# A change to a kernel

A Trainium2 kernel in raw Bass. Each change is traced through the code before it is run; then its result is given, and at the end why.

## The inputs

From the reference program:

~~~python
D_MODEL = 1024
BATCH = 1
SEQ = 128
DEPTH = 1
DEC_BATCH = 1
DEC_SEQ = 1024
PAST_LEN = 128
GRID_W = 64
HEAD_DIM = 64
ATTN_WIDTH = D_MODEL // 2
N_HEADS = ATTN_WIDTH // HEAD_DIM
N_KV_HEADS = max(N_HEADS // 4, 1)
Q_PER_KV = N_HEADS // N_KV_HEADS
KV_WIDTH = N_KV_HEADS * HEAD_DIM
CONV_WIDTH = D_MODEL - ATTN_WIDTH
CONV_K = 3
WINDOW = 128
BLOCK = 128
ROPE_BASE = 10000.0
AXIS_DIM = HEAD_DIM // 2
N_FREQ = AXIS_DIM // 2
N_GROUPS = 4
EXPERTS_PER_GROUP = 8
N_EXPERTS = N_GROUPS * EXPERTS_PER_GROUP
TOP_K = 2
D_EXPERT = D_MODEL // 4
IN_WIDTH = ATTN_WIDTH + 2 * KV_WIDTH + 3 * CONV_WIDTH
EPS = 1e-6
NEG = -1e30
SCALE = HEAD_DIM ** -0.5
kernel_name = "hybrid_swa_shortconv_hmoe_diffusion_step"
_drawn_inputs = setup_inputs
def setup_inputs(seed: int = 0) -> dict:
    key = jax.random.key(seed)
    ks = jax.random.split(key, 32)
    f32 = jnp.float32
    def nrm(k, shape, scale):
        return jax.random.normal(k, shape, f32) * scale
    L, D = DEPTH, D_MODEL
    return {
        "x_prompt": nrm(ks[0], (BATCH, SEQ, D), 1.0),
        "x_sample": nrm(ks[1], (DEC_BATCH, DEC_SEQ, D), 1.0),
        "cache_k": nrm(ks[2], (DEC_BATCH, DEPTH, PAST_LEN, N_KV_HEADS, HEAD_DIM), 1.0),
        "cache_v": nrm(ks[3], (DEC_BATCH, DEPTH, PAST_LEN, N_KV_HEADS, HEAD_DIM), 1.0),
        "c": nrm(ks[4], (DEC_BATCH, D), 1.0),
        "c_ctx": nrm(ks[5], (D,), 1.0),
        "w_mod": nrm(ks[6], (L, D, 6 * D), 0.5 * D ** -0.5),
        "b_mod": nrm(ks[7], (L, 6 * D), 0.02),
        "norm1_g": 1.0 + nrm(ks[8], (L, D), 0.02),
        "w_in": nrm(ks[9], (L, D, IN_WIDTH), D ** -0.5),
        "conv_w": nrm(ks[10], (L, CONV_K, CONV_WIDTH), CONV_K ** -0.5),
        "conv_b": nrm(ks[11], (L, CONV_WIDTH), 0.02),
        "sink": nrm(ks[12], (L, N_HEADS), 0.5),
        "attn_out_g": 1.0 + nrm(ks[13], (L, ATTN_WIDTH), 0.02),
        "conv_out_g": 1.0 + nrm(ks[14], (L, CONV_WIDTH), 0.02),
        "w_o": nrm(ks[15], (L, ATTN_WIDTH + CONV_WIDTH, D), (ATTN_WIDTH + CONV_WIDTH) ** -0.5),
        "norm2_g": 1.0 + nrm(ks[16], (L, D), 0.02),
        "w_coarse": nrm(ks[17], (L, D, N_GROUPS), D ** -0.5),
        "b_coarse": nrm(ks[18], (L, N_GROUPS), 0.01),
        "w_fine": nrm(ks[19], (L, D, N_EXPERTS), D ** -0.5),
        "b_fine": nrm(ks[20], (L, N_EXPERTS), 0.01),
        "w_gate": nrm(ks[21], (L, N_EXPERTS, D, D_EXPERT), D ** -0.5),
        "w_up": nrm(ks[22], (L, N_EXPERTS, D, D_EXPERT), D ** -0.5),
        "w_down": nrm(ks[23], (L, N_EXPERTS, D_EXPERT, D), D_EXPERT ** -0.5),
        "final_g": 1.0 + nrm(ks[24], (D,), 0.02),
    }
def setup_inputs(seed=0):
    import zlib
    import numpy as np
    out = dict(_drawn_inputs(seed))
    spreads = {}
    factors = {'norm1_g': 3.063,
     'conv_b': 8.0,
     'sink': 64.0,
     'attn_out_g': 8.0,
     'conv_out_g': 5.815,
     'norm2_g': 3.738,
     'b_coarse': 6.193,
     'b_fine': 8.0,
     'final_g': 8.106,
     'cache_k': 8.0,
     'cache_v': 8.0}
    for name, (base, spread) in spreads.items():
        noise = np.random.default_rng([zlib.crc32(name.encode()), seed]).standard_normal(out[name].shape)
        drawn = base * np.exp(spread * noise) if base else spread * noise
        out[name] = __import__('jax').numpy.asarray(drawn.astype(out[name].dtype))
    for name, factor in factors.items():
        out[name] = (out[name] * factor).astype(out[name].dtype)
    return out
~~~

## The kernel

This version passes the check below. Parts that the changes do not touch are left out, as marked.

~~~python
import concourse.bass as bass
from concourse import mybir
from contextlib import ExitStack
import numpy as np
P = 128
D = 1024
KD = D // P
N_LAT, N_CTX = 1024, 128
T = N_LAT + N_CTX
NT = T // P
NB = N_LAT // P
HD = 64
KV = 2
QG = 4
H = KV * QG
CG = 4
GROUPS, PER_GROUP = 4, 8
NE = GROUPS * PER_GROUP
TOPK = 2
FE = 256
NROUTE = GROUPS + NE
IN_CHUNKS = 3 * CG + QG + 2
MODS = 12
TG = 3
TGN = T // TG
EPS = 1e-6
NEG = -1e30
SCALE = HD ** -0.5
BIG = 1 << 20
ROUNDS = T // P
KBLK = NB + 3
CTXBLK = NB + 2
def build(nc, a):
    F32, F32R = mybir.dt.float32, mybir.dt.float32r
    I32, U32 = mybir.dt.int32, mybir.dt.uint32
    ACT, ALU = mybir.ActivationFunctionType, mybir.AluOpType
    AX = mybir.AxisListType.X
    ds = bass.ds
    root = ExitStack()
    def allocator(stack, side="left"):
        def sb(name, shape, dt=F32):
            return stack.enter_context(nc.sbuf_tensor(name, shape, dt, side=side))
        return sb
    def sem(name):
        return root.enter_context(nc.semaphore(name))
    class Chain:
        def __init__(self, eng, name):
            self.eng, self.sem, self.count = eng, sem(name), 0
        def link(self, ins):
            ins.then_inc(self.sem, 1)
            self.count = self.count + 1
            self.eng.wait_ge(self.sem, self.count)
    def spread(ap, n):
        return ap.unsqueeze(2).to_broadcast([ap.shape[0], ap.shape[1], n])
    def at(ap, start, n):
        return ap[:, start:start + n] if isinstance(start, int) else ap[:, ds(start, n)]
    def raw(ap):
        return ap.bitcast(F32)
    h2_rows = nc.dram_tensor("h2_rows", (T, D), F32, kind="Internal").ap()
    y_rows = nc.dram_tensor("y_rows", (T + P, D), F32, kind="Internal").ap()
    with root:
        sb = allocator(root)
        PS = root.enter_context(nc.psum_tensor("PS", [P, 8, 512], F32))
        ident = sb("ident", [P, P])
        consts = sb("consts", [P, 32])
        norm1_col, conv_w, conv_b, out_g = (consts[:, 0:8], consts[:, 8:20], consts[:, 20:24],
                                            consts[:, 24:32])
        selrow = sb("selrow", [P, 2, P])
        modG2 = sb("modG2", [P, D])
        logits = sb("logits", [P, NT, NROUTE])
        before = sb("before", [P, P])
        row_id = sb("row_id", [P, NT + 1])
        slot_id = sb("slot_id", [P, P])
        er = sb("er", [P, 2, NE])
        ones = sb("ones", [P, P])
        eps_col = sb("eps_col", [P, 1])
        chain = Chain(None, "s_chain")
        s_const = sem("s_const")
        s_ident = sem("s_ident")
        s_fill = sem("s_fill")
        stack24 = ExitStack()
        sb24 = allocator(stack24)
        cat = sb24("cat", [P, KD, T])
        stack_mod = ExitStack()
        modB = allocator(stack_mod)("modB", [P, 3 * D])
        def mod_dst(s):
            order = (s - 4) * 512
            return modB[:, order:order + 512] if s < 10 else modG2[:, order - 3072:order - 2560]
        stack12 = ExitStack()
        sb12 = allocator(stack12)
        h_hi = sb12("h_hi", [P, KD, T], F32R)
        with ExitStack() as st:
            xs = allocator(st)("xs", [P, NT, D])
        h_lo = sb12("h_lo", [P, KD, T], F32R)
        c_pad = sb12("c_pad", [P, KD, 32])
        wm = sb12("wm", [P, KD, 512])
        s_mod_bias = sem("s_mod_bias")
        s_cvec = sem("s_cvec")
        s_cpad = sem("s_cpad")
        s_xload = [sem(f"s_xload{i}") for i in range(3)]
        s_wm = [sem(f"s_wm{i}") for i in range(3)]
        s_gemv = sem("s_gemv")
        s_modp = sem("s_modp")
        s_mcol = sem("s_mcol")
        s_s1 = sem("s_s1")
        s_std = sem("s_std")
        s_sq = sem("s_sq")
        s_rs = sem("s_rs")
        s_xn = sem("s_xn")
        s_xT = sem("s_xT")
        s_kept = sem("s_kept")
        s_hm = sem("s_hm")
        s_hhi = sem("s_hhi")
        s_hlo = sem("s_hlo")
        with ExitStack() as st:
            sb1 = allocator(st)
            modA = sb1("modA", [P, 2 * D])
            wms = [wm, sb1("wm2", [P, KD, 512]), sb1("wm3", [P, KD, 512])]
            selcol = sb1("selcol", [P, 2])
            craw = sb1("craw", [P, KD, 2])
            s1 = sb1("s1", [P, 2, KD])
            sh1 = sb1("sh1", [P, 2, KD])
            xn = [sb1(f"xn{i}", [P, D]) for i in range(2)]
            sqj = sb1("sqj", [P, D])
            ssq = [sb1(f"ssq{i}", [P, 2]) for i in range(2)]
            with nc.Block() as block:
                @block.sync
                def _(sp):
                    sp.dma_start(craw[:], a["cvec"]).then_inc(s_cvec, 16)
                    sp.dma_start(ident[:], a["ident"]).then_inc(s_ident, 16)
                    sp.dma_start(consts[:, 0:32], a["percol"]).then_inc(s_const, 16)
                    sp.dma_start(selcol[:], a["selcol"]).then_inc(s_const, 16)
                    sp.dma_start(selrow[:], a["selrow"]).then_inc(s_const, 16)
                    for s in range(4):
                        if s == 1:
                            sp.wait_ge(s_fill, 6)
                            sp.dma_start(modA[0:2, :], a["b_mod"][:, 0:2 * D]).then_inc(s_mod_bias, 16)
                            sp.dma_start(modB[0:2, :], a["b_mod"][:, 2 * D:5 * D]).then_inc(s_mod_bias, 16)
                            sp.dma_start(modG2[0:2, :], a["b_mod"][:, 5 * D:]).then_inc(s_mod_bias, 16)
                        if s >= 3:
                            sp.wait_ge(s_gemv, s - 2)
                        sp.dma_start(wms[s % 3][:], a["w_mod"][s]).then_inc(s_wm[s % 3], 16)
                @block.scalar
                def _(act):
                    for part, size in enumerate([2, 3, 4]):
                        first = [0, 2, 5][part]
                        act.dma_start(xs[:, first:first + size, :],
                                      a["x_all"][first * P:(first + size) * P, :].rearrange(
                                          "(t p) n -> p t n", p=P)).then_inc(s_xload[part], 16)
                    act.wait_ge(s_cvec, 16)
                    act.wait_ge(s_fill, 2)
                    act.activation(c_pad[:, :, 0:2], craw[:], ACT.Silu).then_inc(s_cpad, 1)
                    def square(t):
                        b = t % 2
                        act.wait_ge(s_xload[0 if t < 2 else 1 if t < 5 else 2], 16)
                        if t >= 2:
                            act.wait_ge(s_xn, t - 1)
                        act.activation(sqj[:], xs[:, t, :], ACT.Square,
                                       accum_out=ssq[b][:, 0:1]).then_inc(s_sq, 1)
                        act.wait_ge(s_sq, t + 1)
                        act.activation(ssq[b][:, 1:2], ssq[b][:, 0:1], ACT.Sqrt, bias=eps_col[:],
                                       scale=1.0 / D).then_inc(s_std, 1)
                    square(0)
                    square(1)
                    for t in range(NT):
                        act.wait_ge(s_xT, t + 1)
                        act.activation(cat[:, :, t * P:(t + 1) * P], PS[:, 2 * (t % 2):2 * (t % 2) + 2,
                                       :].rearrange("p a (k t) -> p (a k) t", k=4), ACT.Copy
                                       ).then_inc(s_kept, 1)
                        if t + 2 < NT:
                            square(t + 2)
                    for k in range(KD):
                        act.wait_ge(s_hm, 2 * k + 2)
                        act.activation(h_hi[:, k, :], cat[:, k, :], ACT.Copy).then_inc(s_hhi, 1)
                @block.vector
                def _(dve):
                    dve.memset(c_pad[:], 0.0).then_inc(s_fill, 1)
                    dve.memset(eps_col[:], EPS).then_inc(s_fill, 1)
                    dve.memset(ones[:], 1.0).then_inc(s_fill, 1)
                    dve.memset(modA[:], 0.0).then_inc(s_fill, 1)
                    dve.memset(modB[:], 0.0).then_inc(s_fill, 1)
                    dve.memset(modG2[:], 0.0).then_inc(s_fill, 1)
                    def norm(t):
                        b = t % 2
                        dve.wait_ge(s_std, t + 1)
                        dve.reciprocal(ssq[b][:, 0:1], ssq[b][:, 1:2]).then_inc(s_rs, 1)
                        dve.wait_ge(s_rs, t + 1)
                        if t >= 2:
                            dve.wait_ge(s_xT, t - 1)
                        dve.tensor_scalar(xn[b][:], xs[:, t, :], ssq[b][:, 0:1], None,
                                          ALU.mult).then_inc(s_xn, 1)
                    for t in range(4):
                        norm(t)
                    dve.wait_ge(s_mod_bias, 48)
                    for s in range(4):
                        dve.wait_ge(s_gemv, s + 1)
                        dve.tensor_tensor(modA[:, s * 512:s * 512 + 512], PS[:, 4 + s % 2, :],
                                          modA[:, s * 512:s * 512 + 512], ALU.add).then_inc(s_modp, 1)
                        for t in range(2 * s + 4, min(2 * s + 6, NT)):
                            norm(t)
                    dve.wait_ge(s_const, 48)
                    dve.wait_ge(s_mcol, 1)
                    mcol = PS[:, 6, 0:32].rearrange("p (k c) -> p c k", c=2)
                    for c in range(2):
                        dve.scalar_tensor_tensor(s1[:, c, :], mcol[:, c, 8:16], 1.0, norm1_col,
                                                 ALU.add, ALU.mult).then_inc(s_s1, 1)
                        dve.tensor_copy(sh1[:, c, :], mcol[:, c, 0:8]).then_inc(s_s1, 1)
                    for k in range(KD):
                        dve.wait_ge(s_hhi, k + 1)
                        dve.tensor_tensor(h_lo[:, k, :], cat[:, k, :], raw(h_hi[:, k, :]),
                                          ALU.subtract).then_inc(s_hlo, 1)
                @block.gpsimd
                def _(pool):
                    pool.wait_ge(s_s1, 4)
                    pool.wait_ge(s_kept, NT)
                    for k in range(KD):
                        for c, tok in enumerate([slice(0, N_LAT), slice(N_LAT, T)]):
                            pool.tensor_scalar(cat[:, k, tok], cat[:, k, tok], s1[:, c, k:k + 1],
                                               sh1[:, c, k:k + 1], ALU.mult, ALU.add
                                               ).then_inc(s_hm, 1)
                @block.tensor
                def _(pe):
                    def turn(t):
                        b = t % 2
                        pe.wait_ge(s_xn, t + 1)
                        if t >= 2:
                            pe.wait_ge(s_kept, t - 1)
                        cols = xn[b][:].rearrange("p (q k) -> p k q", k=KD)
                        for k in range(KD):
                            last = pe.transpose(PS[:, 2 * b + k // 4, (k % 4) * P:(k % 4 + 1) * P],
                                                cols[:, k, :], ident[:])
                        last.then_inc(s_xT, 1)
                    pe.wait_ge(s_ident, 16)
                    for t in range(4):
                        turn(t)
                    pe.wait_ge(s_cpad, 1)
                    for s in range(4):
                        pe.wait_ge(s_wm[s % 3], 16 * (s // 3 + 1))
                        if s >= 2:
                            pe.wait_ge(s_modp, s - 1)
                        for k in range(KD):
                            j = k % 4
                            last = pe.matmul(PS[32 * j:32 * j + 32, 4 + s % 2, :], c_pad[:, k, :],
                                             wms[s % 3][:, k, :], start=k < 4, stop=k >= 4)
                        last.then_inc(s_gemv, 1)
                        for t in range(2 * s + 4, min(2 * s + 6, NT)):
                            turn(t)
                    pe.wait_ge(s_modp, 4)
                    pe.wait_ge(s_const, 48)
                    for v in range(2):
                        for k in range(KD):
                            cols = modA[:, v * D:(v + 1) * D].rearrange("p (q k) -> p k q", k=KD)
                            o = 2 * (v * KD + k)
                            last = pe.matmul(PS[:, 6, o:o + 2], cols[:, k, :], selcol[:],
                                             start=True, stop=True)
                    last.then_inc(s_mcol, 1)
        s_wi = [sem(f"s_wi{i}") for i in range(2)]
        s_whi = sem("s_whi")
# ... lines 259 to 284 left out
        with ExitStack() as st:
# ... lines 286 to 296 left out
            def banks(s):
                return PS[:, 3 * s:3 * s + 3, 0:TGN]
            def groups(ap):
                return ap.rearrange("p (g n) -> p g n", g=TG)
            with nc.Block() as block:
                @block.sync
                def _(sp):
                    def chunk(n, b, later):
                        if later:
                            sp.wait_ge(s_wlo, n - 1)
                        sp.dma_start(w_raw[b][:].rearrange("p k n -> p (k n)"),
                                     a["w_in"][ds(n, 1), :, :].rearrange("a p n -> p (a n)")
                                     if not isinstance(n, int) else a["w_in"][n]
                                     ).then_inc(s_wi[b], 16)
# ... lines 311 to 349 left out
                    def high(n, b, landed, later):
                        act.wait_ge(s_wi[b], 16 * landed)
                        if later:
                            act.wait_ge(s_proj, n - 1)
                        act.activation(w_hi[b][:], w_raw[b][:], ACT.Copy).then_inc(s_whi, 1)
# ... lines 355 to 391 left out
                def _(pool):
                    pool.memset(kpad[:], 0.0).then_inc(s_pad, 1)
                    pool.memset(vpad[:], 0.0).then_inc(s_pad, 1)
                    pool.memset(ckpad[:], 0.0).then_inc(s_pad, 1)
                    pool.memset(cvpad[:], 0.0).then_inc(s_pad, 1)
# ... lines 397 to 399 left out
                    def low(n, b):
                        dve.wait_ge(s_whi, n + 1)
                        dve.tensor_tensor(w_lo[b][:], w_raw[b][:], raw(w_hi[b][:]),
                                          ALU.subtract).then_inc(s_wlo, 1)
# ... lines 404 to 480 left out
                    dve.wait_ge(s_turned, 1)
                    dve.tensor_copy(nat[:, 0:P], PS[:, 6, 0:P]).then_inc(s_nat, 1)
                    for v in range(KV):
                        r = slice(HD * v, HD * v + HD)
                        ins = dve.tensor_copy(ckpad[r, v, :], PS[r, 6, P:2 * P])
                        if v == 0:
                            turn.link(ins)
                    ins.then_inc(s_nat, 1)
                    for part, blocks in enumerate([range(0, 4), range(4, 8), range(8, 9)]):
                        dve.wait_ge(s_turned, part + 2)
                        first, nb = 1 + blocks[0], len(blocks)
                        if part == 2:
                            first = CTXBLK
                        src = PS[:, 6 + (part + 1) % 2, 0:nb * P].rearrange("p (b n) -> p b n", n=P)
                        for v in range(KV):
                            r = slice(HD * v, HD * v + HD)
                            ins = dve.tensor_copy(vpad[:, first:first + nb, v, r], src[:, :, r])
                            if v == 0:
                                turn.link(ins)
                        if part < 2:
                            ins.then_inc(s_nat, 1)
                        else:
                            turn.link(ins)
                            dve.tensor_copy(nat[:, P:2 * P], src[:, 0, :]).then_inc(s_nat, 1)
                @block.tensor
                def _(pe):
                    def project(n, b):
                        pe.wait_ge(s_wlo, n + 1)
                        for k in range(KD):
                            for g in range(TG):
                                o = PS[:, 3 * b + g, 0:TGN]
                                tok = slice(g * TGN, (g + 1) * TGN)
                                pe.matmul(o, w_hi[b][:, k, :], h_hi[:, k, tok],
                                          start=k == 0, stop=False)
                                pe.matmul(o, w_hi[b][:, k, :], h_lo[:, k, tok],
                                          start=False, stop=False)
                                last = pe.matmul(o, w_lo[b][:, k, :], h_hi[:, k, tok],
                                                 start=False, stop=k == KD - 1)
                        last.then_inc(s_proj, 1)
                    def slice_sum(m, first):
                        pe.wait_ge(s_wmb, 16 * (m + 1))
                        if not first:
                            pe.wait_ge(s_modp2, m)
                        for k in range(KD):
                            j = k % 4
                            last = pe.matmul(PS[32 * j:32 * j + 32, 6, :], c_pad[:, k, :],
                                             wm[:, k, :], start=k < 4, stop=k >= 4)
                        last.then_inc(s_gemv2, 1)
                    def group_pair(i, first):
                        for j in range(6):
                            g = 2 * i + j // 3
                            if j % 3 == 0 and not (first and j == 0):
                                pe.wait_ge(s_taken, 2 * g - 1)
                            if j % 3 == 1 and not (first and j == 1):
                                pe.wait_ge(s_taken, 2 * g)
                            if j % 3 == 2:
                                pe.wait_ge(s_xin, g + 1)
                            project(6 * i + j, j % 2)
                            if j % 3 < 2:
                                slice_sum(4 * i + 2 * (j // 3) + j % 3, first and j == 0)
                    group_pair(0, True)
                    with pe.Fori(1, 2) as i:
                        group_pair(i, False)
                    pe.wait_ge(s_ctx, 16)
                    for n in range(12, IN_CHUNKS + 1):
                        if n < IN_CHUNKS:
                            if n < 14:
                                pe.wait_ge(s_taken, n - 5)
                            else:
                                pe.wait_ge(s_raw, n - 13)
                            project(n, n % 2)
                        c = n - 13
                        if 0 <= c < 5:
                            pe.wait_ge(s_raw, c + 1)
                            if c == 0:
                                pe.wait_ge(s_modp2, 8)
                            else:
                                pe.wait_ge(s_rope, c)
                            for half in range(2):
                                last = pe.matmul(PS[:, 6 + half, :], rope_rot[:],
                                                 work[0][:, half * 512:half * 512 + 512],
                                                 start=True, stop=True)
                            last.then_inc(s_rot, 1)
                    pe.wait_ge(s_rope, 5)
                    pe.wait_ge(s_table, 48)
                    pe.transpose(PS[:, 6, 0:P], work[0][:, N_LAT:T], ident[:])
                    pe.transpose(PS[:, 6, P:2 * P], ck_raw, ident[:]).then_inc(s_turned, 1)
                    pe.wait_ge(s_raw, 6)
                    for part, blocks in enumerate([range(0, 4), range(4, 8), range(8, 9)]):
                        if part:
                            pe.wait_ge(s_nat, part + 1)
                        for m, t in enumerate(blocks):
                            last = pe.transpose(PS[:, 6 + (part + 1) % 2, m * P:(m + 1) * P],
                                                work[0][:, t * P:(t + 1) * P], ident[:])
                        last.then_inc(s_turned, 1)
        s_sink = sem("s_sink")
        s_setup = sem("s_setup")
        s_score = sem("s_score")
        s_ready = sem("s_ready")
        s_masked = sem("s_masked")
        s_exp = sem("s_exp")
        s_inv = sem("s_inv")
        s_prob = sem("s_prob")
        s_pT = sem("s_pT")
        s_pTs = sem("s_pTs")
        s_pv = sem("s_pv")
        s_o = sem("s_o")
        s_wo = [sem(f"s_wo{i}") for i in range(2)]
        s_wog = sem("s_wog")
        s_wohi = sem("s_wohi")
        s_wolo = sem("s_wolo")
        s_edge = sem("s_edge")
        stack12.close()
        stack34 = ExitStack()
        sb34 = allocator(stack34)
        wo_hi = sb34("wo_hi", [P, KD, D], F32R)
        wo_lo = sb34("wo_lo", [P, KD, D], F32R)
        with ExitStack() as st:
            sb3 = allocator(st)
            wo_raw = [sb3(f"wo_raw{i}", [P, D]) for i in range(2)]
            wo_g = sb3("wo_g", [P, D])
            band = sb3("band", [P, 4 * P])
            edge = sb3("edge", [P, KBLK])
            neg_sink = sb3("neg_sink", [P, H])
            scores = sb3("scores", [P, H, 4 * P + 1])
            neg_max = sb3("neg_max", [P, H])
            total = sb3("total", [P, H])
            inv = sb3("inv", [P, H])
            probs = [sb3(f"probs{i}", [P, 4 * P + 1]) for i in range(4)]
            pT = [sb3(f"pT{i}", [P, 4, P]) for i in range(2)]
            qcur = [sb3(f"qcur{i}", [P, QG, P]) for i in range(2)]
            mask = [sb3(f"mask{i}", [P, 4 * P]) for i in range(2)]
            vwin = [sb3(f"vwin{i}", [P, 3, KV, P]) for i in range(2)]
            with nc.Block() as block:
                @block.sync
                def _(sp):
                    sp.dma_start(neg_sink[:], a["sink"].to_broadcast([P, H])).then_inc(s_sink, 16)
                    sp.dma_start(band[:], a["band"]).then_inc(s_sink, 16)
                    for c in range(KD):
                        if c >= 2:
                            sp.wait_ge(s_wolo, c - 1)
                        sp.dma_start(wo_raw[c % 2][:], a["w_o"][c]).then_inc(s_wo[c % 2], 16)
                @block.gpsimd
                def _(pool):
                    for c in range(KD):
                        pool.wait_ge(s_wo[c % 2], 16 * (c // 2 + 1))
                        if c:
                            pool.wait_ge(s_wolo, c)
                        pool.tensor_scalar(wo_g[:], wo_raw[c % 2][:], out_g[:, c:c + 1], 1.0,
                                           ALU.mult, ALU.mult).then_inc(s_wog, 1)
                        pool.wait_ge(s_wog, c + 1)
                        pool.tensor_scalar(wo_hi[:, c, :], wo_g[:], 1.0, 1.0, ALU.mult,
                                           ALU.mult).then_inc(s_wohi, 1)
                        pool.wait_ge(s_wohi, c + 1)
                        pool.tensor_tensor(wo_lo[:, c, :], wo_g[:], raw(wo_hi[:, c, :]),
                                           ALU.subtract).then_inc(s_wolo, 1)
                @block.scalar
                def _(act):
                    def weigh(b, h, wide, later):
                        m = 8 * b + h
                        act.wait_ge(s_masked, m + 1)
                        if later:
                            act.wait_ge(s_pT, m - 3)
                        act.activation(probs[h % 4][:, 0:wide + 1], scores[:, h, 0:wide + 1],
                                       ACT.Exp, bias=neg_max[:, h:h + 1], scale=-1.0,
                                       accum_out=total[:, h:h + 1]).then_inc(s_exp, 1)
                    def out_pT(b, h, wide, later):
                        m = 8 * b + h
                        act.wait_ge(s_pT, m + 1)
                        if later or h >= 2:
                            act.wait_ge(s_pv, m - 1)
                        n = wide // P
                        act.activation(pT[h % 2][:, 0:n, :], PS[:, 2 + h % 2, 0:wide].rearrange(
                            "p (c q) -> p c q", q=P), ACT.Copy).then_inc(s_pTs, 1)
                    def out_o(b, par):
                        act.wait_ge(s_pv, 8 * b + 8)
                        for v in range(KV):
                            r = slice(HD * v, HD * v + HD)
                            dst = cat[r, 0:QG, b * P:(b + 1) * P] if isinstance(b, int) \
                                else cat[r, 0:QG, ds(b * P, P)]
                            src = PS[r, 4 + par + 2 * v, :].rearrange("p (g q) -> p g q", q=P)
                            act.activation(dst, src, ACT.Copy).then_inc(s_o, 1)
                    def step(b, par, first, wide, before):
                        for h in range(H):
                            if h >= 3:
                                out_pT(b, h - 3, wide, not first)
                            elif not first:
                                out_pT(b - 1, h + 5, before, True)
                            weigh(b, h, wide, not (first and h < 4))
                            if h == 3 and not first:
                                out_o(b - 1, 1 - par)
# ... lines 672 to 719 left out
                    def scale(b, h, wide):
                        m = 8 * b + h
                        dve.wait_ge(s_exp, m + 1)
                        dve.reciprocal(inv[:, h:h + 1], total[:, h:h + 1]).then_inc(s_inv, 1)
                        dve.wait_ge(s_inv, m + 1)
                        dve.tensor_scalar(probs[h % 4][:, 1:wide + 1], probs[h % 4][:, 1:wide + 1],
                                          inv[:, h:h + 1], None, ALU.mult).then_inc(s_prob, 1)
# ... lines 727 to 746 left out
                    def score(b, par, h, wide, later):
                        m, v, g = 8 * b + h, h // QG, h % QG
                        if h == 0:
                            pe.wait_ge(s_setup, 3 * b + 1)
                        if later:
                            pe.wait_ge(s_masked, m - 1)
                        bank = PS[:, h % 2, :]
                        if wide == 512:
                            pe.matmul(bank[:, 0:P], qcur[par][:, g, :], ckpad[:, v, :],
                                      start=True, stop=True)
                            pe.matmul(bank[:, P:], qcur[par][:, g, :], at(kpad[:, v, :], b * P, 384),
                                      start=True, stop=True).then_inc(s_score, 1)
                        else:
                            pe.matmul(bank[:, 0:P], qcur[par][:, g, :],
                                      kpad[:, v, CTXBLK * P:(CTXBLK + 1) * P],
                                      start=True, stop=True).then_inc(s_score, 1)
                    def turn(b, h, wide, later):
                        m = 8 * b + h
                        pe.wait_ge(s_prob, m + 1)
                        if later:
                            pe.wait_ge(s_pTs, m - 1)
                        for c in range(wide // P):
                            last = pe.transpose(PS[:, 2 + h % 2, c * P:(c + 1) * P],
                                                probs[h % 4][:, 1 + c * P:1 + (c + 1) * P],
                                                ident[:])
                        last.then_inc(s_pT, 1)
                    def values(b, par, h, wide, later):
                        m, v, g = 8 * b + h, h // QG, h % QG
                        pe.wait_ge(s_pTs, m + 1)
                        if h == 0:
                            pe.wait_ge(s_setup, 3 * b + 3)
                            if later:
                                pe.wait_ge(s_o, 2 * b - 2)
                        n = wide // P
                        for c in range(n):
                            if wide == 512 and c == 0:
                                w = cvpad[:, v, :]
                            else:
                                w = vwin[par][:, c - 1 if wide == 512 else 2, v, :]
                            last = pe.matmul(PS[:, 4 + par + 2 * v, g * P:(g + 1) * P], w,
                                             pT[h % 2][:, c, :],
                                             start=c == 0, stop=c == n - 1)
                        last.then_inc(s_pv, 1)
                    def step(b, par, first, wide, before):
                        for h in range(H):
                            score(b, par, h, wide, not (first and h < 2))
                            if h >= 3:
                                values(b, par, h - 3, wide, not isinstance(b, int) or b >= 2)
                            elif not first:
                                values(b - 1, 1 - par, h + 5, before, True)
                            if h >= 2:
                                turn(b, h - 2, wide, not (first and h < 4))
                            elif not first:
                                turn(b - 1, h + 6, before, True)
                    step(0, 0, True, 512, 0)
                    step(1, 1, False, 512, 512)
                    with pe.Fori(1, 4) as i:
                        step(2 * i, 0, False, 512, 512)
                        step(2 * i + 1, 1, False, 512, 512)
                    step(8, 0, False, 128, 512)
                    values(8, 0, 5, 128, True)
                    turn(8, 6, 128, True)
                    turn(8, 7, 128, True)
                    values(8, 0, 6, 128, True)
                    values(8, 0, 7, 128, True)
        stack23.close()
        s_p4 = sem("s_p4")
        s_p5 = sem("s_p5")
        s_clear4 = sem("s_clear4")
        s_row = sem("s_row")
        s_rowout = sem("s_rowout")
        s_xt = [sem(f"s_xt{i}") for i in range(2)]
        s_csq = sem("s_csq")
        s_fold = sem("s_fold")
        s_folded = sem("s_folded")
        s_chi = sem("s_chi")
        s_clo = sem("s_clo")
        s_sums = sem("s_sums")
        s_gstd = sem("s_gstd")
        s_grs = sem("s_grs")
        s_main = sem("s_main")
        s_att = sem("s_att")
        s_comb = sem("s_comb")
        s_gm = sem("s_gm")
        s_x2 = sem("s_x2")
        s_xsq = sem("s_xsq")
        s_xstd = sem("s_xstd")
        s_xr = sem("s_xr")
        s_h2a = sem("s_h2a")
        s_h2 = sem("s_h2")
        s_h2out = [sem(f"s_h2out{i}") for i in range(2)]
        s_h2T = sem("s_h2T")
        s_h2Tc = sem("s_h2Tc")
        s_route = sem("s_route")
        s_logit = sem("s_logit")
        with ExitStack() as st:
            sb4 = allocator(st, "right")
            rows = sb4("rows", [P, 2, 3, D])
            xt = [sb4(f"xt{i}", [P, D]) for i in range(2)]
            h2 = [sb4(f"h2_{i}", [P, D]) for i in range(2)]
            csq = sb4("csq", [P, KD, P])
            cat_hi = [sb4(f"cat_hi{i}", [P, KD, P], F32R) for i in range(2)]
            cat_lo = [sb4(f"cat_lo{i}", [P, KD, P], F32R) for i in range(2)]
            h2T = sb4("h2T", [P, KD, P])
            w_rt = sb4("w_rt", [P, KD, P])
            b_rt = sb4("b_rt", [P, NROUTE])
            norm2 = sb4("norm2", [P, D])
            att = sb4("att", [P, D])
            mix = sb4("mix", [P, D])
            junk = sb4("junk", [P, D])
            gstd = sb4("gstd", [P, 2])
            grs = sb4("grs", [P, 2])
            xss = sb4("xss", [P, 3])
            ATT_BANKS, CONV_BANKS = PS[:, 0:2, :], PS[:, 2:4, :]
            halves = (lambda ap: ap.rearrange("p (a n) -> p a n", a=2))
            def later(t, n=1):
                return not isinstance(t, int) or t >= n
            def tile(ap, t):
                return ap[:, :, t * P:(t + 1) * P] if isinstance(t, int) else ap[:, :, ds(t * P, P)]
            def chunks(ap):
                return ap.rearrange("p (k n) -> p k n", k=KD)
            with nc.Block() as block:
                @block.sync
                def _(sp):
                    sp.dma_start(norm2[:], a["norm2_g"].to_broadcast([P, D])).then_inc(s_p4, 16)
                    sp.dma_start(b_rt[:], a["b_route"].to_broadcast([P, NROUTE])).then_inc(s_p4, 16)
                    sp.wait_ge(s_clear4, 1)
                    sp.dma_start(w_rt[:, :, 0:NROUTE], a["w_route"]).then_inc(s_p4, 16)
                    def load(t, b):
                        if later(t, 2):
                            sp.wait_ge(s_x2, t - 1)
                        sp.dma_start(xt[b][:], a["x_all"][ds(t * P, P), :]).then_inc(s_xt[b], 16)
                    def store(t, b):
                        sp.wait_ge(s_h2, t + 1)
                        sp.dma_start(h2_rows[ds(t * P, P), :], h2[b][:]).then_inc(s_h2out[b], 16)
                    load(0, 0)
                    load(1, 1)
                    with sp.Fori(0, 3) as i:
                        for b in range(2):
                            load(2 * i + b + 2, b)
                            store(2 * i + b, b)
                    load(8, 0)
                    for t in range(6, NT):
                        store(t, t % 2)
                    sp.dma_start(er[:], a["erow"].rearrange("a e -> (a e)").unsqueeze(0)
                                 .to_broadcast([P, 2 * NE]).rearrange("p (a e) -> p a e", a=2)
                                 ).then_inc(s_p5, 16)
                    sp.dma_start(before[:], a["before"]).then_inc(s_p5, 16)
                    sp.dma_start(row_id[:], a["row_id"]).then_inc(s_p5, 16)
                    sp.dma_start(slot_id[:], a["slot_id"]).then_inc(s_p5, 16)
                    sp.wait_ge(s_h2out[0], 16 * 5)
                    sp.wait_ge(s_h2out[1], 16 * 4)
                @block.gpsimd
                def _(pool):
                    pool.memset(w_rt[:], 0.0).then_inc(s_clear4, 1)
                    def fold(t):
                        pool.wait_ge(s_csq, t + 1)
                        pool.sem_inc(s_fold, 1)
                        four = csq[:].rearrange("p (g c) n -> p g c n", g=2)
                        pool.tensor_tensor(four[:, :, 0:2, :], four[:, :, 0:2, :],
                                           four[:, :, 2:4, :], ALU.add).then_inc(s_folded, 1)
                    fold(0)
                    with pool.Fori(1, NT) as t:
                        fold(t)
                @block.scalar
                def _(act):
                    def prepare(t, b):
                        act.activation(csq[:], tile(cat, t), ACT.Square).then_inc(s_csq, 1)
                        act.activation(cat_hi[b][:], tile(cat, t), ACT.Copy).then_inc(s_chi, 1)
                    def group_std(t):
                        act.wait_ge(s_sums, t + 1)
                        if later(t):
                            act.wait_ge(s_grs, t)
                        act.activation(gstd[:], PS[:, 6, 0:2 * P:P], ACT.Sqrt, bias=eps_col[:],
                                       scale=2.0 / D).then_inc(s_gstd, 1)
                    def body(t, b, first=False, last=False):
                        if not last:
                            prepare(t + 1, 1 - b)
                        act.wait_ge(s_main, t + 1)
                        act.wait_ge(s_grs, t + 1)
                        if not first:
                            act.wait_ge(s_comb, t)
                        act.activation(halves(att[:]), ATT_BANKS, ACT.Copy,
                                       scale=grs[:, 0:1]).then_inc(s_att, 1)
                        if first:
                            act.wait_ge(s_x2, t + 1)
                        else:
                            turned(t - 1, t + 1)
                        act.activation(chunks(junk[:]), tile(cat, t), ACT.Square,
                                       accum_out=xss[:, 0:1]).then_inc(s_xsq, 1)
                        act.wait_ge(s_xsq, t + 1)
# ... lines 938 to 961 left out
                    def low(t, b):
                        dve.wait_ge(s_chi, t + 1)
                        if later(t, 2):
                            dve.wait_ge(s_main, t - 1)
                        dve.tensor_tensor(cat_lo[b][:], tile(cat, t), raw(cat_hi[b][:]),
                                          ALU.subtract).then_inc(s_clo, 1)
                    def group_rs(t):
                        dve.wait_ge(s_gstd, t + 1)
                        if later(t):
                            dve.wait_ge(s_comb, t)
                        dve.reciprocal(grs[:], gstd[:]).then_inc(s_grs, 1)
# ... lines 973 to 1012 left out
                    def logit(t):
                        dve.wait_ge(s_route, t + 1)
                        dve.tensor_tensor(logits[:, ds(t, 1), :] if not isinstance(t, int)
                                          else logits[:, t:t + 1, :],
                                          PS[:, 7:8, 0:NROUTE], b_rt[:].unsqueeze(1), ALU.add
                                          ).then_inc(s_logit, 1)
# ... lines 1019 to 1036 left out
                    def row(r):
                        c, v, n = r // 6, r // 2 % 3, r % 2 * 512
                        if r >= 2:
                            pe.wait_ge(s_rowout, r - 1)
                        pe.matmul(PS[:, 4 + r % 2, :], selrow[:, c, :],
                                  modB[:, v * D + n:v * D + n + 512],
                                  start=True, stop=True).then_inc(s_row, 1)
                    def sums(t):
                        pe.wait_ge(s_folded, t + 1)
                        if later(t):
                            pe.wait_ge(s_gstd, t)
                        for k in (0, 1, 4, 5):
                            last = pe.matmul(PS[:, 6, k // 4 * P:(k // 4 + 1) * P], csq[:, k, :],
                                             ones[:], start=k % 4 == 0, stop=k % 4 == 1)
                        last.then_inc(s_sums, 1)
# ... lines 1052 to 1076 left out
                    def route(t):
                        pe.wait_ge(s_h2Tc, t + 1)
                        if later(t):
                            pe.wait_ge(s_logit, t)
                        for k in range(KD):
                            last = pe.matmul(PS[:, 7, 0:P], h2T[:, k, :], w_rt[:, k, :],
                                             start=k == 0, stop=k == KD - 1)
                        last.then_inc(s_route, 1)
                    def body(t, b, first=False, last=False):
                        main(t, b)
                        if later(t, 2):
                            route(t - 2)
                        if not first:
                            turn(t - 1, 1 - b)
                        if not last:
                            sums(t + 1)
# ... lines 1093 to 1154 left out
        LAP = (NE + 2) // 3
        HALF = KD // 2 * 2 * FE
        FC = FE // P
        with ExitStack() as st:
# ... lines 1159 to 1200 left out
            def tiles(row):
                return row.unsqueeze(1).to_broadcast([P, NT, row.shape[1]])
            def overflow(eng, one_round):
                eng.wait_ge(s_count, 1)
                most = eng.value_load(count[0:1, 0:1], min_val=0, max_val=T)
                with eng.If(most > P):
                    with eng.Fori(0, ROUNDS - 1) as r:
                        with eng.If(most > P * r + P):
                            one_round(r)
            def each_expert(eng, r, one_expert):
                with eng.Fori(0, NE) as e:
                    one_expert(e, NE * r + e)
            def halves(ap):
                return ap.rearrange("p (a n) -> p a n", a=2)
            def banked(ap):
                return ap.rearrange("p (a k) n -> p a (k n)", a=2)
            with nc.Block() as block:
                @block.sync
                def _(sp):
                    def load_gu(n, h):
                        sp.dma_start(w_gu[:, n % 3, h, :], a["w_gu"][n, h]
                                     ).then_inc(s_wgu[n % 3][h], 16)
                    def load_d(n):
                        sp.dma_start(w_d[:, n % 3, :], a["w_down"][n]).then_inc(s_wd[n % 3], 16)
# ... lines 1225 to 1315 left out
                    def high(n, h):
                        act.wait_ge(s_wgu[n % 3][h], 16 * (n // 3 + 1))
                        if n >= 2:
                            act.wait_ge(s_gu, 2 * (n - 2) + h + 1)
                        act.activation(gu_hi[:, n % 2, h, :], w_gu[:, n % 3, h, :], ACT.Copy
                                       ).then_inc(s_hi, 1)
                    def xhigh(n):
                        act.wait_ge(s_turnx, n + 1)
                        if n >= 2:
                            act.wait_ge(s_gu, 2 * (n - 2) + 2)
                        act.activation(banked(xT_hi[:, n % 2, :, :]), PS[:, 3:5, :], ACT.Copy
                                       ).then_inc(s_xhi, 1)
                    def silu(n):
                        act.wait_ge(s_gu, 2 * n + 2)
                        if n >= 1:
                            act.wait_ge(s_a, n)
                        act.activation(silu_g[:], PS[:, n % 2, 0:FE], ACT.Silu).then_inc(s_silu, 1)
                    def turned(n):
                        act.wait_ge(s_turna, n + 1)
                        if n >= 2:
                            act.wait_ge(s_down, n - 1)
                        act.activation(aT[:, n % 2, :, :], PS[:, 2, n % 2 * FE:n % 2 * FE + FE]
                                       .rearrange("p (c n) -> p c n", c=FC), ACT.Copy
                                       ).then_inc(s_aT, 1)
                    def out(n):
                        act.wait_ge(s_down, n + 1)
                        if n >= 2:
                            act.wait_ge(s_out, 16 * (n - 1))
                        act.activation(halves(yrows[:, n % 2, :]), PS[:, 5:7, :], ACT.Copy
                                       ).then_inc(s_y, 1)
# ... lines 1346 to 1405 left out
                def _(dve):
                    chain.eng = dve
                    link = chain.link
                    def low(n, h):
                        dve.wait_ge(s_hi, 2 * n + h + 1)
                        dve.tensor_tensor(gu_lo[:, n % 3, h, :], w_gu[:, n % 3, h, :],
                                          raw(gu_hi[:, n % 2, h, :]), ALU.subtract
                                          ).then_inc(s_lo, 1)
                    def xlow(n):
                        dve.wait_ge(s_xhi, n + 1)
                        dve.tensor_tensor(banked(xT_lo[:, n % 2, :, :]), PS[:, 3:5, :],
                                          banked(raw(xT_hi[:, n % 2, :, :])),
                                          ALU.subtract).then_inc(s_xlo, 1)
                    def product(n):
                        dve.wait_ge(s_silu, n + 1)
                        if n >= 1:
                            dve.wait_ge(s_turna, n)
                        dve.scalar_tensor_tensor(act_a[:], silu_g[:], gtab[:, n:n + 1],
                                                 PS[:, n % 2, FE:2 * FE], ALU.mult, ALU.mult
                                                 ).then_inc(s_a, 1)
# ... lines 1426 to 1465 left out
                    def place(k):
                        return dve.tensor_tensor(
                            match[:, k, :, :], tiles(slot_id[:]), spread(slotf[:, k, :], P),
                            ALU.is_equal).then_inc(s_match, 1)
# ... lines 1470 to 1535 left out
                    def weigh(t):
                        dve.wait_ge(s_yt[t], 16)
                        dve.tensor_tensor(yt[:, t, :], yt[:, t, :], g2row[:, t // NB, :], ALU.mult
                                          ).then_inc(s_g2, 1)
                    def finish(t):
                        dve.wait_ge(s_fstd, t + 1)
                        dve.reciprocal(fss[:, t, 2:3], fss[:, t, 1:2]).then_inc(s_fr, 1)
                        dve.wait_ge(s_fr, t + 1)
                        dve.scalar_tensor_tensor(
                            halves(yt[:, t, :]), PS[:, 2 * (t % 4):2 * (t % 4) + 2, :],
                            fss[:, t, 2:3], halves(fg[:]), ALU.mult, ALU.mult).then_inc(s_fin, 1)
# ... lines 1547 to 1555 left out
                def _(pe):
# ... lines 1557 to 1565 left out
                    def products(o, hi, lo, x, h):
                        for k in range(4):
# ... lines 1568 to 1571 left out
                            last = pe.matmul(o, xT_lo[:, x, kk, :], hi[:, cols], start=False,
                                             stop=kk == KD - 1)
                        return last
                    def gate_up(n, h):
                        pe.wait_ge(s_lo, 2 * n + h + 1)
                        if h == 0:
                            pe.wait_ge(s_xlo, n + 1)
                            if n >= 2:
                                pe.wait_ge(s_a, n - 1)
                        products(PS[:, n % 2, :], gu_hi[:, n % 2, h, :], gu_lo[:, n % 3, h, :],
                                 n % 2, h).then_inc(s_gu, 1)
# ... lines 1583 to 1602 left out
                    def table():
                        for k in range(TOPK):
                            for t in range(NT):
                                last = pe.matmul(
                                    PS[:, 7, 0:2 * NE], match[:, k, t, :],
                                    entry[:, k, t, :, :].rearrange("p a e -> p (a e)"),
                                    start=k == 0 and t == 0, stop=k == TOPK - 1 and t == NT - 1)
                        last.then_inc(s_tabps, 1)
# ... lines 1611 to 1675 left out
                    def rest(t):
                        if t >= 4:
                            pe.wait_ge(s_fin, t - 3)
                        for half in range(2):
                            pe.matmul(PS[:, 2 * (t % 4) + half, :], ident[:],
                                      cat[:, 4 * half:4 * half + 4, t * P:(t + 1) * P],
                                      start=True, stop=False)
                    def add(t):
                        pe.wait_ge(s_g2, t + 1)
                        for half in range(2):
                            last = pe.matmul(PS[:, 2 * (t % 4) + half, :], ident[:],
                                             yt[:, t, half * 512:half * 512 + 512],
                                             start=False, stop=True)
                        last.then_inc(s_x3, 1)
# ... lines 1690 to 1697 left out
def kernel(**inputs):
# ... lines 1699 to 1701 left out
    def cols(v, n=P):
        return v.reshape(-1, n).T
    pair = np.concatenate([np.r_[g * HD:(g + 1) * HD, (QG + g) * HD:(QG + g + 1) * HD]
                           for g in range(QG)])
# ... lines 1706 to 1724 left out
    cos, sin = (np.tile(fn(ang).astype(f), (KV, 1)) for fn in (np.cos, np.sin))
# ... lines 1726 to 1739 left out
    slot_id = np.tile(np.arange(P, dtype=f), (P, 1))
# ... lines 1741 to 1762 left out
    a = {k[3:]: nc.dram_tensor(k, v.shape, mybir.dt.from_np(v.dtype), kind="ExternalInput").ap()
         for k, v in arrays.items()}
    a |= {k: nc.dram_tensor(k, s, mybir.dt.float32, kind="ExternalOutput").ap()
# ... lines 1766 to 1768 left out
    y = got["y_all"]
    return (y[N_LAT:][None], y[:N_LAT][None], got["new_k"].reshape(1, 1, N_CTX, KV, HD),
            got["new_v"].reshape(1, 1, N_CTX, KV, HD))
~~~

## The check

Each version is built for the chip and then run in the instruction-level simulator with its race detector on. The run must end, and the outputs must be finite and agree with the reference within bounds. A version can fail by a data race, a semaphore race, a deadlock, NaN or inf, wrong values, a read of memory that it has not written, or a refusal by the build. The simulator fills memory that was never written with NaN and refuses most reads of bytes that still belong to an earlier tile.

## Change 1, to the kernel above

~~~diff
--- before.py
+++ after.py
@@ -43,6 +43,10 @@
         return sb
     def sem(name):
         return root.enter_context(nc.semaphore(name))
+    early = []
+    def sem_early(name):
+        early.append(nc.alloc_semaphore(name))
+        return early[-1]
     class Chain:
         def __init__(self, eng, name):
             self.eng, self.sem, self.count = eng, sem(name), 0
@@ -95,23 +99,23 @@
         c_pad = sb12("c_pad", [P, KD, 32])
         wm = sb12("wm", [P, KD, 512])
         s_mod_bias = sem("s_mod_bias")
-        s_cvec = sem("s_cvec")
-        s_cpad = sem("s_cpad")
-        s_xload = [sem(f"s_xload{i}") for i in range(3)]
-        s_wm = [sem(f"s_wm{i}") for i in range(3)]
-        s_gemv = sem("s_gemv")
-        s_modp = sem("s_modp")
-        s_mcol = sem("s_mcol")
-        s_s1 = sem("s_s1")
-        s_std = sem("s_std")
-        s_sq = sem("s_sq")
-        s_rs = sem("s_rs")
-        s_xn = sem("s_xn")
-        s_xT = sem("s_xT")
-        s_kept = sem("s_kept")
-        s_hm = sem("s_hm")
-        s_hhi = sem("s_hhi")
-        s_hlo = sem("s_hlo")
+        s_cvec = sem_early("s_cvec")
+        s_cpad = sem_early("s_cpad")
+        s_xload = [sem_early(f"s_xload{i}") for i in range(3)]
+        s_wm = [sem_early(f"s_wm{i}") for i in range(3)]
+        s_gemv = sem_early("s_gemv")
+        s_modp = sem_early("s_modp")
+        s_mcol = sem_early("s_mcol")
+        s_s1 = sem_early("s_s1")
+        s_std = sem_early("s_std")
+        s_sq = sem_early("s_sq")
+        s_rs = sem_early("s_rs")
+        s_xn = sem_early("s_xn")
+        s_xT = sem_early("s_xT")
+        s_kept = sem_early("s_kept")
+        s_hm = sem_early("s_hm")
+        s_hhi = sem_early("s_hhi")
+        s_hlo = sem_early("s_hlo")
         with ExitStack() as st:
             sb1 = allocator(st)
             modA = sb1("modA", [P, 2 * D])
@@ -573,6 +577,7 @@
                             last = pe.transpose(PS[:, 6 + (part + 1) % 2, m * P:(m + 1) * P],
                                                 work[0][:, t * P:(t + 1) * P], ident[:])
                         last.then_inc(s_turned, 1)
+        nc.clear_and_free_semaphores(early)
         s_sink = sem("s_sink")
         s_setup = sem("s_setup")
         s_score = sem("s_score")
~~~

### Trace

1. The diff, hunk by hunk.
- Hunk 1 adds the list `early` and `sem_early(name)`, which calls `nc.alloc_semaphore(name)` and appends the result. No buffer or bank is touched.
- Hunk 2 turns the semaphores from `s_cvec` to `s_hlo` from `sem` into `sem_early`. `s_mod_bias` stays on `sem`.
- Hunk 3 adds `nc.clear_and_free_semaphores(early)` after the second block's tensor program and before `s_sink = sem("s_sink")`.
- Shapes, DMA sizes, PSUM banks and waits inside the blocks are unchanged.

2. Members of `early`: `s_cvec`, `s_cpad`, three `s_xload`, three `s_wm`, and thirteen more (`s_gemv`, `s_modp`, `s_mcol`, `s_s1`, `s_std`, `s_sq`, `s_rs`, `s_xn`, `s_xT`, `s_kept`, `s_hm`, `s_hhi`, `s_hlo`). That makes 21. The peak does not grow: the same 21 existed before, held until `root` closed. The limit on semaphores is therefore no nearer, and a build refusal for lack of semaphores closes.

3. Final values after the first block.
- `s_cvec` is 16 and `s_cpad` is 1.
- Each `s_xload` is 16.
- `s_wm[0]` is 32 (s = 0 and 3), while `s_wm[1]` and `s_wm[2]` are 16.
- `s_gemv` and `s_modp` are 4, `s_mcol` is 1 and `s_s1` is 4.
- `s_std`, `s_sq`, `s_rs`, `s_xn`, `s_xT` and `s_kept` are 9 (NT = 9).
- `s_hm` is 16; `s_hhi` and `s_hlo` are 8.
Every one is nonzero, so a later owner that starts from zero depends on the clear.

4. Does the first block behave differently? `act.wait_ge(s_cvec, 16)` is met by the one `craw` load. For t = 0, `square(0)` waits `s_xload[0]` at 16. For t = 4 it is `s_xload[1]`, also 16. For t = 8 it is `s_xload[2]`, 16, with `s_xn` at 8 or more. At the last s = 3, `pe.wait_ge(s_wm[0], 32)` needs both loads. The thresholds are unchanged and `alloc_semaphore` only supplies another handle. This closes.

5. Does anything use an early semaphore after the clear? The printed second block waits on `s_wlo`, `s_wi`, `s_proj`, `s_whi`, `s_wmb`, `s_modp2`, `s_gemv2`, `s_taken`, `s_xin`, `s_ctx`, `s_raw`, `s_rope`, `s_nat` and `s_table`. None is early. `s_modp2` and `s_gemv2` are different names from `s_modp` and `s_gemv`. Later printed code uses `s_xt`, not `s_xT`, and `s_hi`, not `s_hhi`. The left-out lines cannot be checked, but no printed line reads a freed handle.

6. Could an increment of an early semaphore still be in flight at the clear? The three `s_xload` loads, the four `s_wm` loads and the `craw` load are all waited at their full counts inside the first block. DMA increments are complete there. `s_hlo` is incremented by the last eight subtractions and no printed wait takes it. A whole further block runs before the clear, and the block's end orders the engines. The side before the clear closes by that boundary.

7. What orders the far side? The call stands outside any block. The next statements allocate names in Python and emit no engine instruction. `stack12.close()` and the `sb3` allocations emit none either. The next emitted work is the third block's engine programs. A clear must run as an instruction on some engine, and the engines have separate streams joined only by semaphores. No `wait_ge` and no barrier is printed between `nc.clear_and_free_semaphores(early)` and that block. The boundary that ended the second block lies before the clear, so it orders nothing after it.

8. Does the unordered stretch matter? It does if the freed numbers go to the new names, which is what freeing them just before `s_sink = sem("s_sink")` serves. Taken in list order, `s_sink` would get the number of `s_cvec` (16), `s_setup` that of `s_cpad` (1), `s_score`, `s_ready` and `s_masked` those of `s_xload` (16), `s_exp` that of `s_wm[0]` (32), and `s_wo[0]`, `s_wo[1]` those of `s_std`, `s_sq` (9). The exact assignment is not printed; any reuse gives the same question with other pairs.

9. First instructions of the third block against the clear.
- Sync issues `sp.dma_start(neg_sink[:], ...).then_inc(s_sink, 16)` with no preceding wait, and then the `band` load. For c = 0 and 1 `wo_raw` loads go out at once on `s_wo[0]` and `s_wo[1]`. No wait links these increments to the clear. A clear landing after one would erase part of 16.
- Tensor begins with `score(0, ...)`: `pe.wait_ge(s_setup, 1)`. With a stale value of 1 it passes before setup is done.
- Scalar begins with `act.wait_ge(s_masked, 1)`. A stale 16 passes it, and `scores` would be read early.
- Gpsimd begins with `pool.wait_ge(s_wo[0], 16)`. If gpsimd performs the clear, its own stream has the clear first, but sync, scalar, vector and tensor do not share that order.

10. Could timing close this? A DMA takes about 2 µs until its semaphore rises, so the clear would usually land before sync's increments. That is a duration, not an order. The tensor and scalar waits have no such delay in front of them. The race detector asks for an ordering edge, and none is printed.

11. Could block entry supply the edge? Only if the builder puts a barrier at entry or inside the clearing call. Neither is printed, and the Trainium skill does not say. The printed code contains no edge, though this remains the main route by which the version could pass.

12. Memory effects: no tensor is added or moved, so SBUF and PSUM addresses are unchanged. Data faults such as an early `scores` read would only follow from the semaphore fault, which the detector meets first.

13. Weighing. The riskiest new action is the clear of 21 nonzero semaphores, followed at once by their possible reuse in the third block. The near side is ordered by the second block's end; the far side is ordered by no printed line. First to be met would be an increment of `s_sink` or `s_wo`, or a wait on `s_setup` or `s_masked`, unordered with the clear. The forecast is a semaphore race, with a pass possible if the builder adds a barrier or does not reuse the numbers.

Verdict before the run: it fails with a semaphore race (chance of passing: 36 in 100).

### Result

The version failed with a semaphore race.

~~~text
SemaphoreRace: PE (I-3102) waits for semaphore $106 s_setup >= 1 but is not ordered after Pool (I-2256) (cleared it to 0), which can make it false again: on hardware the wait may pass before that, after it, or never.
~~~

## Trying a fix

Steps 7 to 9 found this fault: nothing orders the third block after `nc.clear_and_free_semaphores(early)`. The clear is Pool's I-2256, and `$106`, now `s_setup`, was cleared there. PE's I-3102 waits for `s_setup >= 1` on its own stream. A handshake on an uncleared semaphore must release all engines.

~~~diff
--- before.py
+++ after.py
@@ -578,5 +578,22 @@
                                                 work[0][:, t * P:(t + 1) * P], ident[:])
                         last.then_inc(s_turned, 1)
+        s_swept = sem("s_swept")
         nc.clear_and_free_semaphores(early)
+        with nc.Block() as block:
+            @block.gpsimd
+            def _(pool):
+                pool.sem_inc(s_swept, 1)
+            @block.sync
+            def _(sp):
+                sp.wait_ge(s_swept, 1)
+            @block.scalar
+            def _(act):
+                act.wait_ge(s_swept, 1)
+            @block.vector
+            def _(dve):
+                dve.wait_ge(s_swept, 1)
+            @block.tensor
+            def _(pe):
+                pe.wait_ge(s_swept, 1)
         s_sink = sem("s_sink")
         s_setup = sem("s_setup")
~~~

Pool increments `s_swept` after its clear, and the other four engines wait for it before the third block. `s_swept` is allocated before the numbers are freed, so the clear cannot touch it. One semaphore is added against 21 freed. The remaining risks are a left-out line that still uses a freed handle, and an increment of `s_hlo` unordered before the clear; the message shows neither. A pass is likely. Chance of passing: 86 in 100.

The patched version passed the check.

The run shows that the added block removes the race; the patched version was not run on a chip. The patch cures the fault and keeps the early free. It gives up any overlap of the third block with the clear. The handshake and the end of the added block were not tested apart, so neither is proven sufficient alone. No other printed place clears semaphores.

## Why change 1 failed

The message shows the rule: a wait and a clear that can make it false must be ordered, and a wait for the new owner's count must come after the clear. Before the change every name held its own semaphore until `root` closed, and none was cleared here. A chip could be harmed (not run): the Trainium skill's architecture overview says engines run in parallel and synchronize only through semaphores, so a stale value could likely let PE read `qcur` before setup ends.

The trace in hindsight. The forecast was right. Step 7 decided it, with the tensor line of step 9. Step 4 is false in "with `s_xn` at 8 or more": `act.wait_ge(s_xn, t - 1)` at t = 8 asks for 7. Step 5 lists `s_gemv2` among the printed waits, but the printed lines only increment it, and it leaves out the wait on `s_turned`; neither is early, so its conclusion stands. The list-order pairing in step 8 was a guess, marked so; the message confirms reuse for `s_setup` but prints no predecessor. The doubts of steps 11 and 13, a barrier in the call or at block entry and no reuse, are settled against a pass. The further pairs named, `s_sink`, `s_wo` and `s_masked`, are likely of the same kind; in the patched version all five engines reach them only after the clear.

To carry over. When a change clears and frees semaphores between two blocks, check that each engine is ordered after the clear before it first waits on or increments a semaphore that reuses a freed number: the earlier block's end does not order the other engines after the clear.
